# A change to a kernel

A Trainium2 kernel in raw Bass. Each change is traced through the code before it is run; then its result is given, and at the end why.

## The inputs

From the reference program:

~~~python
D_MODEL = 1024
BATCH = 1
SEQ = 256
DEPTH = 2
N_MIXERS = 2
N_SSM_LAYERS = (DEPTH + 1) // 2
N_ATTN_LAYERS = DEPTH // 2
SSM_WIDTH = D_MODEL
SSM_GROUP = 16
SSM_GROUPS = SSM_WIDTH // SSM_GROUP
SSM_STATE = 64
DT_MIN = 1e-3
DT_MAX = 1e-1
HEAD_DIM = 128
N_HEADS = D_MODEL // HEAD_DIM
ATTN_WIDTH = N_HEADS * HEAD_DIM
ROT_DIM = HEAD_DIM // 4
ROPE_THETA = 500000.0
MOBA_BLOCK = 256
MOBA_TOPK = 3
Q_CHUNK = 128
NORM_EPS = 1e-6
MLA_HEADS = 8
MLA_NOPE = 64
MLA_ROPE = 32
MLA_V = 64
MLA_Q_RANK = 256
MLA_KV_RANK = 128
Q_BLOCK = 128
CONV_CH = 512
CONV_WIDTH = 31
RET_HEADS = 4
RET_DK = 128
RET_DV = 256
RET_CHUNK = 128
FFN_HIDDEN = -(-8 * D_MODEL // (3 * 256)) * 256
N_BRANCH = 3
ROPE_BASE = 10000.0
EPS = 1e-6
IN_SPLITS = (MLA_Q_RANK, MLA_KV_RANK, MLA_ROPE, 2 * CONV_CH,
             RET_HEADS * RET_DK, RET_HEADS * RET_DK, RET_HEADS * RET_DV, RET_HEADS * RET_DV,
             N_BRANCH * D_MODEL)
_drawn_inputs = setup_inputs
def setup_inputs(seed=0):
    out = dict(first_inputs(seed))
    for name, value in second_inputs(seed + 1).items():
        if name != "x":
            out[name + "_2"] = value
    return out
def setup_inputs(seed=0):
    import zlib
    import numpy as np
    out = dict(_drawn_inputs(seed))
    spreads = {}
    factors = {'norm_g': 3.538,
     'ssm_a_re': 43.493,
     'ssm_b_glu': 8.0,
     'attn_q_gain': 8.0,
     'attn_k_gain': 8.0,
     'ln_ffn_post_2': 16.783,
     'mla_q_norm_2': 21.819,
     'mla_kv_norm_2': 8.0,
     'conv_ln_g_2': 22.512,
     'conv_ln_b_2': 23.856,
     'ret_gn_g_2': 27.552,
     'ln_mix_post_2': 8.0,
     'ln_ffn_pre_2': 3.658,
     'conv_b_dw_2': 8.0,
     'ret_decay_logits_2': 29.72}
    for name, (base, spread) in spreads.items():
        noise = np.random.default_rng([zlib.crc32(name.encode()), seed]).standard_normal(out[name].shape)
        drawn = base * np.exp(spread * noise) if base else spread * noise
        out[name] = __import__('jax').numpy.asarray(drawn.astype(out[name].dtype))
    for name, factor in factors.items():
        out[name] = (out[name] * factor).astype(out[name].dtype)
    return out
~~~

## The kernel

This version passes the check below. Parts that the changes do not touch are left out, as marked.

~~~python
import math
from contextlib import ExitStack
import numpy as np
import concourse.bass as bass
from concourse import mybir
F32 = mybir.dt.float32
F32R = mybir.dt.float32r
I32 = mybir.dt.int32
ALU = mybir.AluOpType
ACT = mybir.ActivationFunctionType
AX = mybir.AxisListType.X
P = 128
SEQ = 256
TT = SEQ // P
D = 1024
DT = D // P
EPS = 1e-6
GROUPS, GROUP, STATE = 64, 16, 64
SUB = 8
NSUB = SEQ // SUB
Q = GROUPS // 2
PARTS = 4
PQ = Q // PARTS
PCOLS = D // PARTS
JB = P // NSUB
GB = GROUPS // PARTS // JB
HEADS, HD = 8, 128
ROT = HD // 4
DEPTH2 = 2
MLA_H, NOPE, ROPE, MV = 8, 64, 32, 64
MQK = NOPE + ROPE
QR, KVR = 256, 128
CONV, TAPS = 512, 31
PAD = TAPS // 2
RH, RDK, RDV = 4, 128, 256
HID = 2816
HT = HID // P
# ... lines 38 to 114 left out
def build(nc, stream, consts, x_in, ssm_ab, ssm_ldt, ssm_bc, rows, qk_gain, positions, decay, conv_p, lat_gain, out):
    table, slots, _ = weight_plan()
    NS = len(slots)
    u_scr = nc.dram_tensor("u_scratch", [SEQ, D], F32, kind="Internal").ap()
    y_scr = nc.dram_tensor("y_scratch", [SEQ, D], F32, kind="Internal").ap()
    ctx = ExitStack()
    with ctx:
        def sb(name, shape, dt=F32, scope=None):
            return (scope or ctx).enter_context(nc.sbuf_tensor(name, shape, dt))
        def sem(name):
            return ctx.enter_context(nc.semaphore(name))
# ... lines 126 to 128 left out
        cst = sb("consts", [P, N_CONST])
# ... lines 130 to 137 stand in the diff
        minus_half = sb("minus_half", [P, 16])
        lg = sb("log_gamma", [P, 16])
        lgw = sb("log_gamma_work", [P, 6, 16])
        rcs = sb("ret_cos_sin", [P, 2, TT, RDK // 2])
# ... lines 142 to 147 stand in the diff
            ab = sb("ssm_ab", [P, 2, Q], F32, s1)
            pdt = sb("ssm_dt", [P, Q], F32, s1)
            par = sb("ssm_par", [P, 20, Q], F32, s1)
# ... lines 151 to 170 stand in the diff
            ev = sb("turn_step", [P, 4, Q], F32, s1)
            yT = hT
        with ExitStack() as s2:
# ... lines 174 to 190 left out
        with ExitStack() as s4:
# ... lines 192 to 204 left out
            gat = sb("gates_T", [P, 3, TT, D], F32, s4)
            with ExitStack() as s5:
                cT = sb("lat_T", [P, TT, QR + KVR + ROPE], F32, s5)
                cnT = sb("lat_norm_T", [P, TT, QR + KVR], F32, s5)
# ... lines 209 to 222 left out
        tp = [ctx.enter_context(nc.psum_tensor(f"turned{i}", [P, 512], F32)) for i in range(2)]
        mx = [ctx.enter_context(nc.psum_tensor(f"mixed{i}", [P, 512], F32)) for i in range(2)]
        consts_in, x_ld, ssm_in = sem("consts_in"), sem("x_in"), sem("ssm_in")
# ... lines 226 to 228 left out
        slot_used = sem("slots_used")
# ... lines 230 to 232 left out
        mixed = sem("mixed_ready")
# ... lines 234 to 236 left out
        rows_normed = sem("rows_normed")
# ... lines 238 to 248 left out
        toeplitz_zero = sem("toeplitz_zero")
        b_mats_made = sem("b_mats_made")
# ... lines 251 to 256 stand in the diff
        u_ordered = sem("u_ordered")
        u_groups_copied = sem("u_groups_copied")
        state_terms_read = sem("state_terms_read")
        states_made = sem("states_made")
        y_copied = sem("y_copied")
        gelu_in = sem("gelu_in")
        gelu_tanh_made = sem("gelu_tanh_made")
        gelu_made = sem("gelu_made")
# ... lines 265 to 267 left out
        glu_rows = sem("glu_rows")
# ... lines 269 to 276 left out
        attn_rows = sem("attn_rows")
# ... lines 278 to 282 left out
        outs_scaled = sem("outs_scaled")
# ... lines 284 to 286 left out
        lat_rows = sem("lat_rows")
# ... lines 288 to 316 left out
        ret_rows = sem("ret_rows")
# ... lines 318 to 321 left out
        merged = sem("merged")
# ... lines 323 to 327 left out
        ffn_tanh = sem("ffn_tanh")
# ... lines 329 to 335 stand in the diff
        qk_gain_in = sem("qk_gain_in")
        layer_params_in = sem("layer_params_in")
        out_stored = sem("out_stored")
        dve_steps = sem("dve_steps")
        pool_steps = sem("pool_steps")
        u_stored = [sem(f"u_stored{i}") for i in range(2)]
        mix_at, turn_at = {}, {}
# ... lines 343 to 399 left out
        def _(pe):
# ... lines 401 to 403 left out
            def f_tiles(chunk):
                if ".uq." in chunk:
                    return c_hi, c_lo, 0
                if ".ukv." in chunk:
                    return c_hi, c_lo, QR // P
                if ".down." in chunk:
# ... lines 410 to 416 stand in the diff
                    s = slots[pos]
                    c = table[s["chunk"]]
                    par, w = c["index"] % 2, s["width"]
                    hi, lo, k0 = f_tiles(s["chunk"])
                    first, last = pos == c["first"], pos == c["first"] + c["n"] - 1
                    pe.wait_ge(lo_made, pos + 1)
                    for t in range(TT):
                        if first and acc_user[par]:
                            who, value = reader_of(acc_user[par], t)
                            pe.wait_ge(who, value)
                        for kk in range(s["nk"]):
                            k = k0 + s["k"] + kk
                            wh = w_hi[:, pos % R, kk * w:(kk + 1) * w]
                            wl = w_lo[:, pos % R, kk * w:(kk + 1) * w]
                            xh, xl = (f[:, k, t * P:(t + 1) * P] for f in (hi, lo))
                            o = acc[par][t][:, 0:w]
                            pe.matmul(o, xh, wh, start=first and kk == 0, stop=False)
                            pe.matmul(o, xl, wh, start=False, stop=False)
                            i = pe.matmul(o, xh, wl, start=False, stop=last and kk == s["nk"] - 1)
                    i.then_inc(slot_used, 1)
                    acc_user[par] = s["chunk"]
                    pos += 1
            def mix(name, who, value):
                n = len(mix_at)
                mix_at[name] = (n, pos)
                if mix_user[n % 2]:
                    pe.wait_ge(mix_user[n % 2][0], mix_user[n % 2][1])
                mix_user[n % 2] = (who, value)
                return mx[n % 2]
            def turn(name, ktiles, src, ready, feeds=False):
                for k in range(0, ktiles, 2):
                    n = len(turn_at)
                    turn_at[f"{name}.{k // 2}"] = (n, pos)
# ... lines 450 to 456 stand in the diff
                    i.then_inc(turned, 1)
                    if feeds and k >= 4:
                        run(1)
                if feeds:
                    for back in range(min(2, ktiles // 2) - 1, -1, -1):
                        pe.wait_ge(turned_lo, len(turn_at) - back)
                        run(1)
            def split_made():
                pe.wait_ge(turned_lo, len(turn_at))
# ... lines 466 to 473 stand in the diff
                    b = mix(f"ssm{qd}.taps{e}", taps_copied, 2 * qd + e + 1)
                    rowsel = slice(64 * e, 64 * e + 64)
                    for q in range(PQ):
                        o = b[:, q * GROUP:(q + 1) * GROUP]
                        pe.matmul(o, bm[rowsel, 0, q, :], bc[rowsel, 2, :, PQ * qd + q], start=True, stop=False)
                        i = pe.matmul(o, bm[rowsel, 1, q, :], bc[rowsel, 3, :, PQ * qd + q], start=False, stop=True)
                    i.then_inc(mixed, 1)
                for n in range(4):
                    b = mix(f"ssm{qd}.bt{n}", b_T_copied, 4 * qd + n + 1)
                    for k in range(4):
# ... lines 484 to 491 stand in the diff
                    i = pe.transpose(b[:, g * P:(g + 1) * P], uo[:, g, :, :].rearrange("p m c -> p (m c)"), ident)
                i.then_inc(mixed, 1)
                pe.wait_ge(b_T_copied, 4 * (qd + 1))
                pe.wait_ge(u_groups_copied, qd + 1)
                b = mix(f"ssm{qd}.b", state_terms_read, qd + 1)
                for j in range(JB):
                    for g in range(GB):
# ... lines 499 to 516 stand in the diff
                for e in range(2):
                    rowsel = slice(64 * e, 64 * e + 64)
# ... lines 519 to 536 stand in the diff
                    nonlocal spare
# ... lines 538 to 540 left out
                for i in range(n_heads + 1):
# ... lines 542 to 565 left out
                    if i > 0:
# ... lines 567 to 573 left out
                        x.then_inc(mixed, 1)
            pe.wait_ge(attn_qk_roped, 8)
# ... lines 576 to 587 stand in the diff
                for n in range(2):
                    b = mix(f"L{l}.cin{n}", conv_in, 2 * l + n + 1)
# ... lines 590 to 593 left out
                    x.then_inc(mixed, 1)
# ... lines 595 to 608 left out
                for h in range(RH + 1):
                    if h < RH:
# ... lines 611 to 615 left out
                        x.then_inc(mixed, 1)
                    if h > 0:
                        pe.wait_ge(ret_scores, RH * l + h)
                        b = mix(f"L{l}.ro{h - 1}", ret_o_copied, RH * l + h)
                        for n in range(TT):
                            for m in range(TT):
                                x = pe.matmul(b[:, n * RDV:(n + 1) * RDV], r_s[:, (h - 1) % 2, m, n * P:(n + 1) * P],
# ... lines 623 to 629 stand in the diff
                    for k in range(4):
                        x = pe.transpose(b[:, k * P:(k + 1) * P], cacc[:, k, t * P:(t + 1) * P], ident)
                    x.then_inc(mixed, 1)
# ... lines 633 to 635 left out
                for n in range(2):
# ... lines 637 to 640 left out
                            x = pe.transpose(b[:, kk * SEQ + t * P:kk * SEQ + (t + 1) * P], gt[:, t, k * P:(k + 1) * P], ident)
# ... lines 642 to 664 stand in the diff
                sp.dma_start(pdt[64 * e:64 * e + 64, :], ssm_ldt[e, :].partition_broadcast(STATE)).then_inc(ssm_in, 16)
            sp.dma_start(posi[:, :], positions).then_inc(ssm_in, 16)
            sp.dma_start(cst[:, :], consts).then_inc(consts_in, 16)
            for s, d in enumerate(slots):
                n = d["nk"] * d["width"]
                if s >= R:
# ... lines 671 to 676 stand in the diff
        @block.scalar
        def _(act):
            pos = 0
            def make_hi(s):
                n = slots[s]["nk"] * slots[s]["width"]
                act.wait_ge(raw_in[s % R], 16 * (s // R + 1))
                if s >= R:
                    act.wait_ge(slot_used, s - R + 1)
                act.activation(w_hi[:, s % R, 0:n], raw[:, s % R, 0:n], ACT.Copy).then_inc(hi_made, 1)
            splits = splitter(make_hi)
            def take(name):
                n, p = mix_at[name]
                splits(p + R - 1)
                act.wait_ge(mixed, n + 1)
                return mx[n % 2]
            def run(n):
                nonlocal pos
                for name, end in chunks_ending(pos, pos + n):
                    splits(end + R - 1)
                    evac(name)
                pos += n
            def turn_hi(name, dst, ktiles, scale=1.0, k0=0):
                for k in range(0, ktiles, 2):
                    n, p = turn_at[f"{name}.{k // 2}"]
                    splits(p + R - 1)
                    act.wait_ge(turned, n + 1)
                    nk = min(2, ktiles - k)
                    act.activation(dst[:, k0 + k:k0 + k + nk, :], tp[n % 2][:, 0:nk * SEQ].rearrange("p (k t) -> p k t", t=SEQ),
                                   ACT.Copy, scale=scale).then_inc(turned_hi, 1)
# ... lines 706 to 717 left out
            def evac(name):
# ... lines 719 to 730 left out
                for t, b in enumerate(banks_of(act, name)):
# ... lines 732 to 773 left out
                    elif kind == "ffn.":
                        n = HT * l + 2 * i + t
                        if n >= 4:
                            act.wait_ge(ffn_rows, n - 3)
                        act.activation(ft[:, i % 2, t, :], b[:, 0:FCH], ACT.Tanh, scale=0.5).then_inc(ffn_tanh, 1)
            square_sums("hn", x_ld, 16, 0)
            act.wait_ge(ssm_in, 64)
# ... lines 781 to 783 left out
            act.wait_ge(angles, 1)
# ... lines 785 to 792 stand in the diff
                    if qd > 0:
                        act.wait_ge(toeplitz_in, 16 * SUB * qd)
# ... lines 795 to 813 stand in the diff
                        col = (2 * g + e) * GROUP
                        x = act.activation(yk[:, :, col:col + GROUP], b[:, g * P:(g + 1) * P].rearrange("p (l c) -> p l c", c=GROUP), ACT.Copy)
                    x.then_inc(y_copied, 1)
                act.wait_ge(y_copied, 2 * qd + 2)
                for j in range(JB):
                    col = qd * PCOLS + j * GB * GROUP
                    act.dma_start(y_scr[:, col:col + GB * GROUP].rearrange("(k l) d -> k l d", l=SUB),
                                  yk[32 * j:32 * j + 32, :, :]).then_inc(y_stored, 16)
# ... lines 822 to 841 stand in the diff
            turn_hi("yg", f_hi, DT, 0.125)
            run(8)
            square_sums("h1", x_updated, 3)
            turn_hi("h1", f_hi, DT)
            run(16)
            def heads(tag, n_heads, dk, qk, probs, probs_t, stt, base, masked, spare, per_gap):
# ... lines 848 to 852 left out
                for i in range(n_heads + 1):
# ... lines 854 to 861 left out
                    if i < n_heads:
                        b = take(f"{tag}.s{i}")
                        act.wait_ge(max_found, base + i + 1)
                        for t in range(TT):
                            src, col, scale = ((a_s[:, i % 2, t, :], t, 1.0) if masked else
# ... lines 867 to 925 left out
        def _(dve):
# ... lines 927 to 936 left out
            def take(name):
                n, p = mix_at[name]
                splits(p + R - 1)
                dve.wait_ge(mixed, n + 1)
                return mx[n % 2]
            def run(n):
                nonlocal pos
                for name, end in chunks_ending(pos, pos + n):
                    splits(end + R - 1)
                    evac(name)
                pos += n
            def turn_lo(name, hi, lo, ktiles, scale=1.0, k0=0):
                for k in range(0, ktiles, 2):
                    n, p = turn_at[f"{name}.{k // 2}"]
                    splits(p + R - 1)
                    dve.wait_ge(turned_hi, n + 1)
                    nk = min(2, ktiles - k)
                    dve.scalar_tensor_tensor(out=lo[:, k0 + k:k0 + k + nk, :].rearrange("p k t -> p (k t)"),
                                             in0=tp[n % 2][:, 0:nk * SEQ], scalar=scale,
                                             in1=hi[:, k0 + k:k0 + k + nk, :].rearrange("p k t -> p (k t)").bitcast(F32),
                                             op0=ALU.mult, op1=ALU.subtract).then_inc(turned_lo, 1)
            def stt(o, a, s, b, op0=ALU.mult, op1=ALU.mult):
                return dve.scalar_tensor_tensor(out=o, in0=a, scalar=s, in1=b, op0=op0, op1=op1)
            def tt(o, a, b, op):
                return dve.tensor_tensor(o, a, b, op)
# ... lines 962 to 978 left out
            def evac(name):
# ... lines 980 to 1040 left out
                if kind == "glu." and name[0] != "L":
                    for t in range(TT):
                        dve.wait_ge(glu_tanh, 2 * i + t + 1)
                        stt(yT[:, t, cols], junk[:, 512 * t:512 * (t + 1)], 1.0, yT[:, t, cols], ALU.add).then_inc(glu_rows_half, 1)
                        dve.wait_ge(glu_rows_half, 2 * i + t + 1)
                        tt(yT[:, t, cols], yT[:, t, cols], zT[:, t, cols], ALU.mult).then_inc(glu_rows, 1)
# ... lines 1047 to 1053 stand in the diff
            ang = flat[:, 0:N_ANG]
            turns_w, cos_w, sin_w = (flat[:, k * N_ANG:(k + 1) * N_ANG] for k in (1, 2, 3))
# ... lines 1056 to 1059 left out
            tt(ang[:, 0:Q], li, pdt[:, :], ALU.mult).then_inc(dve_steps, count())
# ... lines 1061 to 1067 left out
            for w, quarter in ((sin_w, 0.0), (cos_w, 0.25)):
# ... lines 1069 to 1078 left out
                if quarter:
                    ts(w, w, math.pi / 2, None, ALU.add).then_inc(dve_steps, count())
                    dve.wait_ge(dve_steps, count.n)
                last = ts(w, w, PI_IN, -PI_IN, ALU.min, ALU.max)
                if not quarter:
# ... lines 1084 to 1091 stand in the diff
            dve.tensor_copy(rcs[:, :, :, :].rearrange("p a t n -> p a (t n)"), both[:, :, Q:Q + RDK]).then_inc(dve_steps, count())
            dve.tensor_copy(mcs[:, :, :, :].rearrange("p a t n -> p a (t n)"), both[:, :, Q + RDK:N_ANG]).then_inc(dve_steps, count())
            dve.tensor_copy(par[:, 3:5, :], both[:, :, 0:Q]).then_inc(dve_steps, count())
# ... lines 1095 to 1130 left out
            for o, a, b, op in ((f_r, lr, li, ALU.add), (f_i, li, lr, ALU.subtract)):
# ... lines 1132 to 1135 left out
                dve.wait_ge(dve_steps, count.n)
                tt(o, t1, rden, ALU.mult).then_inc(dve_steps, count())
# ... lines 1138 to 1158 stand in the diff
                    if n == 1:
# ... lines 1160 to 1168 stand in the diff
                        i.then_inc(dve_steps, count())
            def scan_states(qd):
                b = take(f"ssm{qd}.b")
                dve.wait_ge(turns_made, 1)
                q0 = PQ * qd
                ec, es = (turn[:, c, q0:q0 + PQ, :] for c in range(2))
                br, bi = (b[:, c * PQ * NSUB:(c + 1) * PQ * NSUB].rearrange("p (q k) -> p q k", k=NSUB) for c in range(2))
                s0, s1_, s2__, s3_ = (sw[:, c, :, :] for c in range(4))
# ... lines 1177 to 1185 left out
                for o, x in ((s1_, s0), (s3_, s2__)):
                    dve.tensor_tensor_scan(f2(o), f2(rho[:, q0:q0 + PQ, :]), f2(x), 0.0, ALU.mult, ALU.add).then_inc(dve_steps, count())
                dve.wait_ge(dve_steps, count.n)
                if qd > 1:
                    dve.wait_ge(gelu_made, qd - 1)
                g0, g1 = (gw[:, t, :].rearrange("p (q k) -> p q k", k=NSUB) for t in range(2))
                tt(s0, s1_, ec, ALU.mult).then_inc(dve_steps, count())
                tt(s2__, s3_, es, ALU.mult).then_inc(dve_steps, count())
# ... lines 1194 to 1204 stand in the diff
                cols = slice(qd * PCOLS, (qd + 1) * PCOLS)
                y, u, gg = yT[:, :, cols], uT[:, :, cols], gw[:, :, :]
                dve.wait_ge(states_made, min(qd + 2, PARTS))
                if qd > 0:
                    dve.wait_ge(gelu_made, qd)
                tt(gg, u, g[:, cols].unsqueeze(1).broadcast_to([P, TT, PCOLS]), ALU.mult).then_inc(dve_steps, count())
# ... lines 1211 to 1217 left out
                tt(gg, gg, y, ALU.mult).then_inc(gelu_in, 1)
# ... lines 1219 to 1232 stand in the diff
            turn_lo("yg", f_hi, f_lo, DT, 0.125)
            run(8)
            def qk_norm_rope(i):
# ... lines 1236 to 1254 left out
                for t in range(TT):
                    cs = [cst[:, c + t * half:c + (t + 1) * half].unsqueeze(1).broadcast_to([P, 4, half]) for c in (C_COS1, C_SIN1)]
                    x1, x2 = v[t][:, :, 0:half], v[t][:, :, half:ROT]
# ... lines 1258 to 1505 left out
        def _(pool):
            count = Count()
            def tt(o, a, b, op):
                return pool.tensor_tensor(o, a, b, op)
# ... lines 1510 to 1532 left out
            pool.memset(turn[:, 1, :, 0:1], 0.0).then_inc(pool_steps, count())
            pool.tensor_copy(v[:, 0:2, :], u8).then_inc(pool_steps, count())
            pool.tensor_copy(rho[:, :, :], par[:, 12, :].unsqueeze(2).broadcast_to([P, Q, NSUB])).then_inc(pool_steps, count())
# ... lines 1536 to 1538 left out
            while n < NSUB:
# ... lines 1540 to 1546 stand in the diff
                    pool.wait_ge(pool_steps, count.n)
                    tt(turn[:, o, :, n:2 * n], w0, w1, op).then_inc(pool_steps, count())
                    pool.wait_ge(pool_steps, count.n)
                if 2 * n < NSUB:
# ... lines 1551 to 1554 left out
                    tt(v[:, 0, :], v[:, 2, :], v[:, 3, :], ALU.subtract).then_inc(pool_steps, count())
                    pool.tensor_scalar(v[:, 1, :], w0[:, :, 0:1].rearrange("p q k -> p (q k)"), 2.0, None, ALU.mult).then_inc(pool_steps, count())
                    pool.wait_ge(pool_steps, count.n)
# ... lines 1558 to 1569 stand in the diff
                        pool.wait_ge(pool_steps, count.n - 1)
                    elif qd > 0:
                        pool.wait_ge(c_mats_made, qd)
                    tt(tmp2[:, :, :, :], pi, x1, ALU.mult).then_inc(pool_steps, count())
                    pool.wait_ge(pool_steps, count.n)
                    i = tt(o[n], o[n], tmp2[:, :, :, :], op)
                    if n == 1:
# ... lines 1577 to 1604 stand in the diff
            pool.wait_ge(rows_normed, 4)
# ... lines 1606 to 1662 left out
        lat, conv = QR + KVR + ROPE, 2 * CONV
# ... lines 1664 to 1724 left out
~~~

## The check

Each version is built for the chip and then run in the instruction-level simulator with its race detector on. The run must end, and the outputs must be finite and agree with the reference within bounds. A version can fail by a data race, a semaphore race, a deadlock, NaN or inf, wrong values, a read of memory that it has not written, or a refusal by the build. The simulator fills memory that was never written with NaN and refuses most reads of bytes that still belong to an earlier tile. The race detector takes semaphore waits and drains, with what follows from them, as order. Queue order serves between TensorE's matmuls and transposes, except in the row-tile case below; on another engine it does not order a compute instruction's write after an earlier compute instruction's read, whatever the distance. It also counts as data races, when nothing orders them, two engines on one PSUM bank and 32-partition quadrant, reads included; two matmuls from different row tiles of one tiling mode into one bank and quadrant; and two Pool instructions in which different Q7 cores both read or both write the same 16 partitions, the cores being counted from each operand's start partition. A wait on an engine's compute instruction covers its earlier compute instructions. Most reads of SBUF or PSUM bytes last written under another tensor's name are refused, padding included.

## Change 1, to the kernel above

~~~diff
--- before.py
+++ after.py
@@ -130,8 +130,6 @@
         ident = cst[:, C_ID:C_ID + P]
         xT = sb("x_T", [P, TT, D])
         hT = sb("h_T", [P, TT, D])
-        f_hi = sb("act_F_hi", [P, DT, SEQ], F32R)
-        f_lo = sb("act_F_lo", [P, DT, SEQ], F32R)
         gains = sb("gains", [P, 2, D])
         junk = sb("junk", [P, D])
         stat = sb("stat", [P, 256])
@@ -142,6 +140,13 @@
         mcs = sb("mla_cos_sin", [P, 2, TT, ROPE // 2])
         posf = sb("positions_f", [P, TT])
         posi = sb("positions_i", [P, TT], I32)
+        with ExitStack() as s0:
+            f0_hi = sb("hn_F_hi", [P, DT, SEQ], F32R, s0)
+            f0_lo = sb("hn_F_lo", [P, DT, SEQ], F32R, s0)
+        with ExitStack() as s0:
+            mm = sb("toeplitz", [P, 2, SUB, PCOLS], F32, s0)
+        f_hi = sb("act_F_hi", [P, DT, SEQ], F32R)
+        f_lo = sb("act_F_lo", [P, DT, SEQ], F32R)
         with ExitStack() as s1:
             uT = sb("u_T", [P, TT, D], F32, s1)
             zT = sb("z_T", [P, TT, D], F32, s1)
@@ -151,20 +156,17 @@
             pw = sb("powers", [P, 2, SUB + 1, Q], F32, s1)
             pwb = sb("powers_reversed", [P, 2, SUB, Q], F32, s1)
             bc = sb("ssm_bc", [P, 4, GROUP, Q], F32, s1)
-            fb = sb("ssm_fb", [P, 2, GROUP, Q], F32, s1)
             turn = sb("turns", [P, 2, Q, NSUB], F32, s1)
             rho = sb("decays", [P, Q, NSUB], F32, s1)
             bm = sb("b_mats", [P, 2, PQ, SUB * GROUP], F32, s1)
-            cm = sb("c_mats", [P, 2, PQ, SUB * GROUP], F32, s1)
-            tmp = sb("mat_tmp", [P, PQ, SUB, GROUP], F32, s1)
+            cm = sb("c_mats", [P, 2, 2, PQ, SUB * GROUP], F32, s1)
             bt = sb("b_mats_T", [P, 2, PQ, P], F32, s1)
             kts = sb("taps_T", [P, PQ, 2, GROUP], F32, s1)
-            mm = sb("toeplitz", [P, SUB, PCOLS], F32, s1)
-            uk = sb("u_sub", [P, SUB, GB * GROUP], F32, s1)
+            uk = sb("u_sub", [P, 2, SUB, GB * GROUP], F32, s1)
             uo = sb("u_by_group", [P, GB, SUB, GROUP], F32, s1)
-            ug = sb("u_groups", [P, GB, P], F32, s1)
+            ug = sb("u_groups", [P, 2, GB, P], F32, s1)
             sw = sb("scan_work", [P, 4, PQ, NSUB], F32, s1)
-            st = sb("states", [P, 2, PQ, NSUB], F32, s1)
+            st = sb("states", [P, 2, 2, PQ, NSUB], F32, s1)
             yk = sb("y_sub", [P, SUB, GB * GROUP], F32, s1)
             gw = sb("gelu_work", [P, TT, PCOLS], F32, s1)
             tmp2 = sb("c_mat_tmp", [P, PQ, SUB, GROUP], F32, s1)
@@ -251,6 +253,7 @@
         c_mats_made = sem("c_mats_made")
         taps_copied = sem("taps_copied")
         b_T_copied = sem("b_T_copied")
+        y_ready = sem("y_ready")
         u_copied = sem("u_copied")
         z_tanh = sem("z_tanh")
         z_silu = sem("z_silu")
@@ -329,7 +332,7 @@
         ffn_rows = sem("ffn_rows")
         decay_in = sem("decay_in")
         ssm_mats_in = sem("ssm_mats_in")
-        u_sub_in = sem("u_sub_in")
+        u_sub_in = [sem(f"u_sub_in{i}") for i in range(2)]
         toeplitz_in = sem("toeplitz_in")
         y_stored = sem("y_stored")
         y_in = sem("y_in")
@@ -410,7 +413,7 @@
                     return h2_hi, h2_lo, 0
                 if ".conv_o." in chunk:
                     return f_hi, f_lo, 4
-                return f_hi, f_lo, 0
+                return (f0_hi, f0_lo, 0) if chunk.startswith("ssm_in") else (f_hi, f_lo, 0)
             def run(n):
                 nonlocal pos
                 for _ in range(n):
@@ -450,7 +453,7 @@
                     if n >= 2:
                         pe.wait_ge(turned_lo, n - 1)
                     for t in range(TT):
-                        who, value = ready(t)
+                        who, value = ready(t, k)
                         pe.wait_ge(who, value)
                         for kk in range(min(2, ktiles - k)):
                             i = pe.transpose(tp[n % 2][:, kk * SEQ + t * P:kk * SEQ + (t + 1) * P], src(t, k + kk), ident)
@@ -466,8 +469,8 @@
             def tiles_of(tensor):
                 return lambda t, k: tensor[:, t, k * P:(k + 1) * P]
             pe.wait_ge(consts_in, 16)
-            turn("hn", DT, tiles_of(hT), lambda t: (rows_normed, t + 1), True)
-            run(4)
+            turn("hn", DT, tiles_of(hT), lambda t, k: (rows_normed, t + 1), True)
+            run(12)
             def taps_and_turned_b(qd):
                 pe.wait_ge(b_mats_made, qd + 1)
                 for e in range(2):
@@ -484,8 +487,7 @@
                         c, q = divmod(4 * n + k, PQ)
                         i = pe.transpose(b[:, k * P:(k + 1) * P], bm[:, c, q, :], ident)
                     i.then_inc(mixed, 1)
-            taps_and_turned_b(0)
-            for qd in range(PARTS):
+            def state_terms(qd):
                 pe.wait_ge(u_ordered, qd + 1)
                 b = mix(f"ssm{qd}.u", u_groups_copied, qd + 1)
                 for g in range(GB):
@@ -499,18 +501,19 @@
                         q, e = 2 * j + g // 2, g % 2
                         for c in range(2):
                             i = pe.matmul(b[64 * e:64 * e + 64, (c * PQ + q) * NSUB:(c * PQ + q + 1) * NSUB],
-                                          bt[:, c, q, 64 * e:64 * e + 64], ug[:, g, j * NSUB:(j + 1) * NSUB],
+                                          bt[:, c, q, 64 * e:64 * e + 64], ug[:, qd % 2, g, j * NSUB:(j + 1) * NSUB],
                                           start=True, stop=True, skip_group_check=True)
                 i.then_inc(mixed, 1)
-                run(2)
+            def outputs(qd):
                 pe.wait_ge(toeplitz_in, 16 * SUB * (qd + 1))
-                banks = [mix(f"ssm{qd}.y{e}", y_copied, 2 * qd + e + 1) for e in range(2)]
                 for e in range(2):
+                    if qd > 0:
+                        pe.wait_ge(y_copied, 2 * qd - 1 + e)
                     for j in range(JB):
                         for g in range(e, GB, 2):
                             col = (GB * j + g) * GROUP
-                            o = banks[e][32 * j:32 * j + 32, (g // 2) * P:(g // 2 + 1) * P]
-                            pe.matmul(o, ug[:, g, j * NSUB:(j + 1) * NSUB], mm[:, :, col:col + GROUP],
+                            o = tp[e][32 * j:32 * j + 32, (g // 2) * P:(g // 2 + 1) * P]
+                            pe.matmul(o, ug[:, qd % 2, g, j * NSUB:(j + 1) * NSUB], mm[:, qd % 2, :, col:col + GROUP],
                                       start=(g == e), stop=False, skip_group_check=True)
                 pe.wait_ge(states_made, qd + 1)
                 pe.wait_ge(c_mats_made, qd + 1)
@@ -519,18 +522,24 @@
                     for j in range(JB):
                         for g in range(e, GB, 2):
                             q = 2 * j + g // 2
-                            o = banks[e][32 * j:32 * j + 32, (g // 2) * P:(g // 2 + 1) * P]
+                            o = tp[e][32 * j:32 * j + 32, (g // 2) * P:(g // 2 + 1) * P]
                             for c in range(2):
-                                i = pe.matmul(o, st[rowsel, c, q, :], cm[rowsel, c, q, :], start=False,
+                                i = pe.matmul(o, st[rowsel, qd % 2, c, q, :], cm[rowsel, qd % 2, c, q, :], start=False,
                                               stop=(c == 1), skip_group_check=True)
-                    i.then_inc(mixed, 1)
+                    i.then_inc(y_ready, 1)
+            taps_and_turned_b(0)
+            state_terms(0)
+            for qd in range(PARTS):
                 if qd + 1 < PARTS:
                     taps_and_turned_b(qd + 1)
-            turn("y", DT, tiles_of(yT), lambda t: (gelu_made, PARTS), True)
+                    state_terms(qd + 1)
+                outputs(qd)
+            pe.wait_ge(y_copied, 2 * PARTS)
+            turn("y", DT, tiles_of(yT), lambda t, k: (gelu_made, k // 2 + 1), True)
             run(4)
-            turn("yg", DT, tiles_of(yT), lambda t: (glu_rows, 2 + t + 1), True)
+            turn("yg", DT, tiles_of(yT), lambda t, k: (glu_rows, 2 * (k // 4) + t + 1), True)
             run(4)
-            turn("h1", DT, tiles_of(hT), lambda t: (rows_normed, 2 + t + 1), True)
+            turn("h1", DT, tiles_of(hT), lambda t, k: (rows_normed, 2 + t + 1), True)
             run(12)
             def heads(tag, n_heads, dk, dv, src_q, src_k, src_v, qk, probs, probs_t, base, masked, v_ready, spare, per_gap):
                 def fill_gap():
@@ -576,12 +585,12 @@
             heads("attn", HEADS, HD, HD, lambda t, h: qT[:, t, h * HD:(h + 1) * HD],
                   lambda t, h: kT[:, t, h * HD:(h + 1) * HD], lambda t, h: vT[:, t, h * HD:(h + 1) * HD],
                   a_qk, a_p, a_pt, 0, True, lambda h: 2 * (h // 4) + 2, 16, 1)
-            turn("attn_o", DT, tiles_of(hT), lambda t: (attn_rows, t + 1), True)
+            turn("attn_o", DT, tiles_of(hT), lambda t, k: (attn_rows, t + 1), True)
             run(4)
             for l in range(DEPTH2):
-                turn(f"L{l}.h", DT, tiles_of(hT), lambda t: (rows_normed, 4 + 4 * l + t + 1), True)
+                turn(f"L{l}.h", DT, tiles_of(hT), lambda t, k: (rows_normed, 4 + 4 * l + t + 1), True)
                 run(8)
-                turn(f"L{l}.lat", 3, tiles_of(cnT), lambda t: (lat_rows, 2 * l + t + 1))
+                turn(f"L{l}.lat", 3, tiles_of(cnT), lambda t, k: (lat_rows, 2 * l + t + 1))
                 split_made()
                 run(12)
                 pe.wait_ge(conv_glu_rows, TT * (l + 1))
@@ -623,7 +632,7 @@
                                               rv[:, m, (h - 1) * RDV:h * RDV], start=(m == 0), stop=(m == TT - 1))
                         x.then_inc(mixed, 1)
                 turn(f"L{l}.mo", 4, lambda t, k: mo[:, t, 2 * k:2 * k + 2, :].rearrange("p h d -> p (h d)"),
-                     lambda t: (outs_scaled, 2 * (HEADS + MLA_H * (l + 1))))
+                     lambda t, k: (outs_scaled, 2 * (HEADS + MLA_H * (l + 1))))
                 pe.wait_ge(conv_summed, l + 1)
                 for t in range(TT):
                     b = mix(f"L{l}.cback{t}", conv_normed, 2 * l + t + 1)
@@ -642,23 +651,31 @@
                     x.then_inc(mixed, 1)
                 pe.wait_ge(conv_split, l + 1)
                 run(4)
-                turn(f"L{l}.ro", DT, tiles_of(hT), lambda t: (ret_rows, 2 * l + t + 1), True)
+                turn(f"L{l}.ro", DT, tiles_of(hT), lambda t, k: (ret_rows, 2 * l + t + 1), True)
                 run(4)
-                turn(f"L{l}.merged", DT, lambda t, k: gat[:, 0, t, k * P:(k + 1) * P], lambda t: (merged, 4 * (l + 1)), True)
+                turn(f"L{l}.merged", DT, lambda t, k: gat[:, 0, t, k * P:(k + 1) * P], lambda t, k: (merged, 4 * l + 2 * (k // 4) + t + 1), True)
                 run(4)
-                turn(f"L{l}.h2", DT, tiles_of(hT), lambda t: (rows_normed, 6 + 4 * l + t + 1), True)
+                turn(f"L{l}.h2", DT, tiles_of(hT), lambda t, k: (rows_normed, 6 + 4 * l + t + 1), True)
                 for c in range(HT // 2 + 1):
                     if 0 < c < HT // 2:
                         run(4)
                     if c > 0:
                         turn(f"L{l}.hid{c - 1}", 2, lambda t, k: fh[:, (c - 1) % 2, t, k * P:(k + 1) * P],
-                             lambda t: (ffn_rows, HT * l + 2 * c - 1 + t))
+                             lambda t, k: (ffn_rows, HT * l + 2 * c - 1 + t))
                 run(10)
                 split_made()
                 run(12)
             assert pos == NS, (pos, NS)
         @block.sync
         def _(sp):
+            def load_u(qd):
+                sp.wait_ge(u_stored[qd // 2], 16 * TT)
+                if qd > 1:
+                    sp.wait_ge(u_ordered, qd - 1)
+                for j in range(JB):
+                    col = qd * PCOLS + j * GB * GROUP
+                    sp.dma_start(uk[32 * j:32 * j + 32, qd % 2, :, :],
+                                   u_scr[:, col:col + GB * GROUP].rearrange("(k m) d -> k m d", m=SUB)).then_inc(u_sub_in[qd % 2], 16)
             sp.dma_start(xT[:, :, :], x_in).then_inc(x_ld, 16)
             sp.dma_start(ab[:, :, :], ssm_ab).then_inc(ssm_in, 16)
             for e in range(2):
@@ -671,6 +688,17 @@
                     sp.wait_ge(lo_made, s - R + 1)
                 src = stream[d["off"]:d["off"] + P * n].rearrange("(p n) -> p n", p=P)
                 sp.dma_start(raw[:, s % R, 0:n], src).then_inc(raw_in[s % R], 16)
+                if s == 9:
+                    for qd in range(2):
+                        load_u(qd)
+                if s == 18:
+                    for qd in range(2, PARTS):
+                        load_u(qd)
+                    for qd in range(PARTS):
+                        sp.wait_ge(y_stored, 16 * JB * (qd + 1))
+                        cols = slice(qd * PCOLS, (qd + 1) * PCOLS)
+                        for t in range(TT):
+                            sp.dma_start(yT[:, t, cols], y_scr[t * P:(t + 1) * P, cols]).then_inc(y_in, 16)
             sp.wait_ge(x_normed, 4 * DEPTH2)
             sp.dma_start(out, xT[:, :, :]).then_inc(out_stored, 16)
             sp.wait_ge(out_stored, 16)
@@ -785,8 +813,8 @@
             flat = sw[:, :, :, :].rearrange("p a q k -> p (a q k)")
             act.activation(flat[:, 2 * N_ANG:4 * N_ANG], flat[:, 2 * N_ANG:4 * N_ANG], ACT.Sin).then_inc(sines, 1)
             splits(R - 1)
-            turn_hi("hn", f_hi, DT)
-            run(8)
+            turn_hi("hn", f0_hi, DT)
+            run(16)
             def taps_and_turned_b(qd):
                 for e in range(2):
                     b = take(f"ssm{qd}.taps{e}")
@@ -795,19 +823,20 @@
                     act.activation(kts[:, :, e, :], b[:, 0:PQ * GROUP].rearrange("p (q c) -> p q c", c=GROUP),
                                    ACT.Copy).then_inc(taps_copied, 1)
                 act.wait_ge(taps_copied, 2 * qd + 2)
-                if qd > 0:
-                    act.wait_ge(mixed, mix_at[f"ssm{qd - 1}.y1"][0] + 1)
+                if qd > 1:
+                    act.wait_ge(y_ready, 2 * qd - 2)
                 act.wait_ge(toeplitz_zero, 1)
                 taps = kts[:, :, :, :].rearrange("p q e c -> p (q e c)")
                 for s in range(SUB):
-                    act.dma_start(mm[0:GROUP * (s + 1), s, :], taps[GROUP * (SUB - 1 - s):P, :]).then_inc(toeplitz_in, 16)
+                    act.dma_start(mm[0:GROUP * (s + 1), qd % 2, s, :], taps[GROUP * (SUB - 1 - s):P, :]).then_inc(toeplitz_in, 16)
                 for n in range(4):
                     b = take(f"ssm{qd}.bt{n}")
                     act.activation(bt[:, n // 2, 4 * (n % 2):4 * (n % 2) + 4, :], b[:, :].rearrange("p (q c) -> p q c", c=P),
                                    ACT.Copy).then_inc(b_T_copied, 1)
             def y_out(qd):
                 for e in range(2):
-                    b = take(f"ssm{qd}.y{e}")
+                    act.wait_ge(y_ready, 2 * qd + e + 1)
+                    b = tp[e]
                     if qd > 0:
                         act.wait_ge(y_stored, 16 * JB * qd)
                     for g in range(GB // 2):
@@ -822,20 +851,24 @@
             def gelu_tanh(qd):
                 act.wait_ge(gelu_in, qd + 1)
                 act.activation(gw[:, :, :], gw[:, :, :], ACT.Tanh, scale=math.sqrt(2.0 / math.pi)).then_inc(gelu_tanh_made, 1)
-            taps_and_turned_b(0)
-            for qd in range(PARTS):
-                act.wait_ge(u_sub_in, 16 * JB * (qd + 1))
+            def u_groups(qd):
+                act.wait_ge(u_sub_in[qd % 2], 16 * JB * (qd // 2 + 1))
                 if qd > 0:
                     act.wait_ge(mixed, mix_at[f"ssm{qd - 1}.u"][0] + 1)
-                act.activation(uo[:, :, :, :], uk[:, :, :].rearrange("p m (g c) -> p g m c", c=GROUP), ACT.Copy).then_inc(u_ordered, 1)
+                act.activation(uo[:, :, :, :], uk[:, qd % 2, :, :].rearrange("p m (g c) -> p g m c", c=GROUP), ACT.Copy).then_inc(u_ordered, 1)
                 b = take(f"ssm{qd}.u")
-                act.activation(ug[:, :, :], b[:, :].rearrange("p (g k) -> p g k", k=P), ACT.Copy).then_inc(u_groups_copied, 1)
+                if qd > 1:
+                    act.wait_ge(y_ready, 2 * qd - 2)
+                act.activation(ug[:, qd % 2, :, :], b[:, :].rearrange("p (g k) -> p g k", k=P), ACT.Copy).then_inc(u_groups_copied, 1)
+            taps_and_turned_b(0)
+            u_groups(0)
+            for qd in range(PARTS):
+                if qd + 1 < PARTS:
+                    taps_and_turned_b(qd + 1)
+                    u_groups(qd + 1)
                 if qd > 0:
                     gelu_tanh(qd - 1)
-                run(2)
                 y_out(qd)
-                if qd + 1 < PARTS:
-                    taps_and_turned_b(qd + 1)
             gelu_tanh(PARTS - 1)
             turn_hi("y", f_hi, DT, 0.5)
             run(8)
@@ -1047,7 +1080,7 @@
             dve.memset(minus_half[:, :], -0.5).then_inc(minus_half_set, 1)
             dve.memset(pw[:, 0, 0, :], 1.0).then_inc(dve_steps, count())
             dve.memset(pw[:, 1, 0, :], 0.0).then_inc(dve_steps, count())
-            dve.memset(st[:, :, :, 0:1], 0.0).then_inc(dve_steps, count())
+            dve.memset(st[:, :, :, :, 0:1], 0.0).then_inc(dve_steps, count())
             dve.wait_ge(consts_in, 16)
             dve.wait_ge(ssm_in, 64)
             flat = sw[:, :, :, :].rearrange("p a q k -> p (a q k)")
@@ -1084,8 +1117,7 @@
                     last.then_inc(dve_steps, count())
             last.then_inc(angles, 1)
             apply_norm(0, "norm0")
-            turn_lo("hn", f_hi, f_lo, DT)
-            dve.memset(mm[:, :, :], 0.0).then_inc(toeplitz_zero, 1)
+            turn_lo("hn", f0_hi, f0_lo, DT)
             dve.wait_ge(sines, 1)
             dve.wait_ge(ssm_mag, 1)
             both = flat[:, 2 * N_ANG:4 * N_ANG].rearrange("p (a n) -> p a n", a=2)
@@ -1138,21 +1170,24 @@
                 dve.wait_ge(dve_steps, count.n)
             dve.wait_ge(ssm_mats_in, 16)
             fbb = [f.unsqueeze(1).broadcast_to([P, GROUP, Q]) for f in (f_r, f_i)]
-            w = [junk[:, 0:512].rearrange("p (c q) -> p c q", q=Q), junk[:, 512:1024].rearrange("p (c q) -> p c q", q=Q)]
-            for o, b0, b1, op in ((fb[:, 0, :, :], 0, 1, ALU.subtract), (fb[:, 1, :, :], 1, 0, ALU.add)):
-                tt(w[0], bc[:, b0, :, :], fbb[0], ALU.mult).then_inc(dve_steps, count())
-                tt(w[1], bc[:, b1, :, :], fbb[1], ALU.mult).then_inc(dve_steps, count())
-                dve.wait_ge(dve_steps, count.n)
-                tt(o, w[0], w[1], op).then_inc(dve_steps, count())
-                dve.wait_ge(dve_steps, count.n)
+            w = [x[:, n:n + 512].rearrange("p (c q) -> p c q", q=Q) for x in (junk, flat) for n in (0, 512)]
+            tt(w[0], bc[:, 0, :, :], fbb[0], ALU.mult).then_inc(dve_steps, count())
+            tt(w[1], bc[:, 1, :, :], fbb[1], ALU.mult).then_inc(dve_steps, count())
+            tt(w[2], bc[:, 1, :, :], fbb[0], ALU.mult).then_inc(dve_steps, count())
+            tt(w[3], bc[:, 0, :, :], fbb[1], ALU.mult).then_inc(dve_steps, count())
+            dve.wait_ge(dve_steps, count.n)
+            tt(bc[:, 0, :, :], w[0], w[1], ALU.subtract).then_inc(dve_steps, count())
+            tt(bc[:, 1, :, :], w[2], w[3], ALU.add).then_inc(dve_steps, count())
+            dve.wait_ge(dve_steps, count.n)
             ts(bc[:, 3, :, :], bc[:, 3, :, :], -1.0, None, ALU.mult).then_inc(c_negated, 1)
             dve.wait_ge(c_negated, 1)
             def b_mats(qd):
                 if qd > 0:
                     dve.wait_ge(mixed, mix_at[f"ssm{qd - 1}.bt3"][0] + 1)
                 q0 = PQ * qd
+                tmp = junk[:, :].rearrange("p (q m c) -> p q m c", m=SUB, c=GROUP)
                 pr, pi = (pwb[:, c, :, q0:q0 + PQ].rearrange("p m q -> p q m").unsqueeze(3).broadcast_to([P, PQ, SUB, GROUP]) for c in range(2))
-                fr, fi = (fb[:, c, :, q0:q0 + PQ].rearrange("p c q -> p q c").unsqueeze(2).broadcast_to([P, PQ, SUB, GROUP]) for c in range(2))
+                fr, fi = (bc[:, c, :, q0:q0 + PQ].rearrange("p c q -> p q c").unsqueeze(2).broadcast_to([P, PQ, SUB, GROUP]) for c in range(2))
                 o = [bm[:, c, :, :].rearrange("p q (m c) -> p q m c", c=GROUP) for c in range(2)]
                 for n, (x0, x1, op) in enumerate(((fr, fi, ALU.subtract), (fi, fr, ALU.add))):
                     tt(o[n], pr, x0, ALU.mult).then_inc(dve_steps, count())
@@ -1160,9 +1195,9 @@
                         dve.wait_ge(dve_steps, count.n - 1)
                     elif qd > 0:
                         dve.wait_ge(b_mats_made, qd)
-                    tt(tmp[:, :, :, :], pi, x1, ALU.mult).then_inc(dve_steps, count())
+                    tt(tmp, pi, x1, ALU.mult).then_inc(dve_steps, count())
                     dve.wait_ge(dve_steps, count.n)
-                    i = tt(o[n], o[n], tmp[:, :, :, :], op)
+                    i = tt(o[n], o[n], tmp, op)
                     if n == 1:
                         i.then_inc(b_mats_made, 1)
                     else:
@@ -1194,11 +1229,11 @@
                 tt(g0, s3_, ec, ALU.mult).then_inc(dve_steps, count())
                 tt(g1, s1_, es, ALU.mult).then_inc(dve_steps, count())
                 dve.wait_ge(dve_steps, count.n)
-                if qd > 0:
-                    dve.wait_ge(mixed, mix_at[f"ssm{qd - 1}.y1"][0] + 1)
+                if qd > 1:
+                    dve.wait_ge(y_ready, 2 * qd - 2)
                 n = NSUB - 1
-                tt(st[:, 0, :, 1:], s0[:, :, 0:n], s2__[:, :, 0:n], ALU.subtract).then_inc(dve_steps, count())
-                tt(st[:, 1, :, 1:], g0[:, :, 0:n], g1[:, :, 0:n], ALU.add).then_inc(states_made, 1)
+                tt(st[:, qd % 2, 0, :, 1:], s0[:, :, 0:n], s2__[:, :, 0:n], ALU.subtract).then_inc(dve_steps, count())
+                tt(st[:, qd % 2, 1, :, 1:], g0[:, :, 0:n], g1[:, :, 0:n], ALU.add).then_inc(states_made, 1)
             def gelu(qd):
                 dve.wait_ge(y_in, 16 * TT * (qd + 1))
                 g = gain_row(dve, "d_skip")
@@ -1219,14 +1254,16 @@
                 dve.wait_ge(gelu_tanh_made, qd + 1)
                 stt(y, gg, 1.0, y, ALU.add).then_inc(gelu_made, 1)
             b_mats(0)
-            run(8)
+            run(16)
+            dve.wait_ge(slot_used, 16)
+            dve.memset(mm[:, :, :, :], 0.0).then_inc(toeplitz_zero, 1)
+            b_mats(1)
             for qd in range(PARTS):
                 scan_states(qd)
-                if qd + 1 < PARTS:
-                    b_mats(qd + 1)
+                if qd + 2 < PARTS:
+                    b_mats(qd + 2)
                 if qd > 0:
                     gelu(qd - 1)
-                run(2)
             gelu(PARTS - 1)
             turn_lo("y", f_hi, f_lo, DT, 0.5)
             run(8)
@@ -1540,7 +1577,7 @@
                 a_r, a_i = (turn[:, c, :, 0:n] for c in range(2))
                 b_r, b_i = (v[:, c, :].unsqueeze(2).broadcast_to([P, Q, n]) for c in range(2))
                 w0, w1 = (x[:, 0:Q * n].rearrange("p (q k) -> p q k", k=n) for x in (
-                    cm[:, 0, :, :].rearrange("p q n -> p (q n)"), cm[:, 1, :, :].rearrange("p q n -> p (q n)")))
+                    cm[:, 0, 0, :, :].rearrange("p q n -> p (q n)"), cm[:, 0, 1, :, :].rearrange("p q n -> p (q n)")))
                 for o, x, y, op in ((0, b_r, b_i, ALU.subtract), (1, b_i, b_r, ALU.add)):
                     tt(w0, a_r, x, ALU.mult).then_inc(pool_steps, count())
                     tt(w1, a_i, y, ALU.mult).then_inc(pool_steps, count())
@@ -1558,12 +1595,12 @@
                 n *= 2
             pool.memset(ev[:, 3, 0:1], 0.0).then_inc(turns_made, 1)
             def c_mats(qd):
-                if qd > 0:
-                    pool.wait_ge(mixed, mix_at[f"ssm{qd - 1}.y1"][0] + 1)
+                if qd > 1:
+                    pool.wait_ge(y_ready, 2 * qd - 2)
                 q0 = PQ * qd
                 pr, pi = (pw[:, c, 1:SUB + 1, q0:q0 + PQ].rearrange("p m q -> p q m").unsqueeze(3).broadcast_to([P, PQ, SUB, GROUP]) for c in range(2))
                 cr, ci = (bc[:, c, :, q0:q0 + PQ].rearrange("p c q -> p q c").unsqueeze(2).broadcast_to([P, PQ, SUB, GROUP]) for c in (2, 3))
-                o = [cm[:, c, :, :].rearrange("p q (m c) -> p q m c", c=GROUP) for c in range(2)]
+                o = [cm[:, qd % 2, c, :, :].rearrange("p q (m c) -> p q m c", c=GROUP) for c in range(2)]
                 for n, (x0, x1, op) in enumerate(((cr, ci, ALU.add), (ci, cr, ALU.subtract))):
                     tt(o[n], pr, x0, ALU.mult).then_inc(pool_steps, count())
                     if n == 1:
@@ -1577,28 +1614,12 @@
                         i.then_inc(c_mats_made, 1)
                     else:
                         i.then_inc(pool_steps, count())
-            def load_u(qd):
-                pool.wait_ge(u_stored[qd // 2], 16 * TT)
-                if qd > 0:
-                    pool.wait_ge(u_ordered, qd)
-                for j in range(JB):
-                    col = qd * PCOLS + j * GB * GROUP
-                    pool.dma_start(uk[32 * j:32 * j + 32, :, :],
-                                   u_scr[:, col:col + GB * GROUP].rearrange("(k m) d -> k m d", m=SUB)).then_inc(u_sub_in, 16)
             pool.wait_ge(c_negated, 1)
             pool.wait_ge(powers_made, 1)
             c_mats(0)
-            load_u(0)
             load_gain(2)
-            for qd in range(PARTS):
-                if qd + 1 < PARTS:
-                    load_u(qd + 1)
-                pool.wait_ge(y_stored, 16 * JB * (qd + 1))
-                for t in range(TT):
-                    cols = slice(qd * PCOLS, (qd + 1) * PCOLS)
-                    pool.dma_start(yT[:, t, cols], y_scr[t * P:(t + 1) * P, cols]).then_inc(y_in, 16)
-                if qd + 1 < PARTS:
-                    c_mats(qd + 1)
+            for qd in range(1, PARTS):
+                c_mats(qd)
             load_gain(3)
             load_gain(4)
             roots_of_norm(1)
~~~

### Trace

1. Hunks in order.
- f_hi and f_lo move; f0_hi/f0_lo, mm and f_hi/f_lo share one 16 KiB range through closed scopes.
- fb and tmp go; cm, mm, uk, ug and st get two halves; y_ready is added; u_sub_in becomes a pair.
- ssm_in chunks read f0; `ready` takes k.
- PE order becomes taps/b, state_terms, outputs; y moves from mx to tp[e].
- SP takes load_u and the y loads at s == 9 and s == 18.
- ACT runs 16 slots first, then has u_groups.
- DVE: mm zeroed after `slot_used` 16; fb goes into bc through junk and flat; b_mats runs one quarter further ahead.
- Pool: cm halves; load_u and the y loads leave.

2. Shared range. f_hi is 8·256·4 = 8192 B, so each pair is 16384 B; mm is 2·8·256·4 = 16384 B. The ranges coincide. Does mm overwrite f0 too soon? PE runs slots: `turn("hn", ..., True)` gives 2 at k=4,6 and 2 after, then `run(12)`, total 16. `dve.wait_ge(slot_used, 16)` precedes the memset. The turn_lo reads of f0_hi are covered by PE's `turned_lo` 3 and 4. Both halves are memset before any DMA, since ACT waits `toeplitz_zero`. The old run(8) plus four run(2) also made 16.

3. Does f_hi overwrite mm while PE reads it? turn_hi("y") waits `turned` for a transpose that PE issues after outputs(3). The Trainium skill's TensorE page has matmuls completing in program order, so the increment covers the mm reads. The toeplitz DMAs are covered by PE's toeplitz_in wait. The y turn writes each tile pair of f_hi and f_lo before the glu slot that reads it. This closes.

4. kts is single, and toeplitz DMAs for quarter 1 go out before outputs(0). Can increments mix? `if qd > 0: act.wait_ge(toeplitz_in, 16 * SUB * qd)` stands before the kts write. At qd=1 ACT holds until 128, so only quarter 0 can meet PE's 128. Quarter 2 follows 256. This line closes both the kts overwrite and the count.

5. mm, ug, st and cm halves. Quarter 2 reuses half 0 under `y_ready` ≥ 2·2−2 = 2, which is the end of outputs(0); quarter 3 needs 4, the end of outputs(1). All four writers carry it. Single bt: ACT's copy at qd=1 takes ssm1.bt0, whose transposes come after state_terms(0) on PE. bm: b_mats waits bt3 of the previous quarter. uo: `mixed` of the previous u.

6. tp as output banks. For qd=0 there is no y_copied wait; the hn turn ended with turned_lo 4, so both banks were read. qd=1: e=0 waits 1, e=1 waits 2, matching one increment per (qd,e). qd=3: 5 and 6. Before turn y, 8. Row tiles: tp[e] gets only st rows 64e, so two row tiles of one mode never meet in it. `start=(g == e)` clears per quadrant j, then g+2 overwrites its own columns.

7. mx numbering: ssm0 takes 0 to 7 (taps, bt, u, b), ssm1 8 to 15. n=9 waits the user of n=7, state_terms_read 1, from scan_states(0). DVE order is b_mats(0), run(16), memset, b_mats(1), scan 0. PE's taps(1) needs b_mats_made 2, which is already issued by then. No cycle.

8. Middle trip. DVE: b_mats(2), scan 1, b_mats(3) waiting mixed 22, then gelu(0). PE reaches 22 in taps(2) after outputs(0), which needs ACT's u_groups(1), states_made 1 and c_mats 1. taps(2) needs state_terms_read 2, given by scan 1, and ACT copies made before `gelu_tanh(0)`. ACT then waits gelu_in 1, which DVE gives after y_in 32; SP gives that after y_out(0), earlier on ACT. Last trip: scan 2, gelu(1), scan 3, gelu(2), gelu(3); from DVE, PE's taps(3) needs only state_terms_read 3 and b_mats_made 4. It runs through.

9. SP stall. At s == 9 SP waits u_stored[0], needing chunk 0 (slots 0 to 3) with splits up to 4+R−1. At s == 18 it holds until all y_stored. Meanwhile ACT and DVE ask splits(16+R−1). With R = 4 and an exclusive bound this is slot 18, exactly loaded. R and splitter are in left-out lines; with that bound a larger R would block, but no printed line shows one.

10. Semaphore counts of DMAs. The DMA page warns that two transfers in flight on one semaphore can fill each other's count. u_sub_in[0]: load_u(2) follows u_ordered 1, itself after the 64 wait; [1] likewise by u_ordered 2. y_in: quarter 1's loads follow y_out(1), which follows gelu_tanh(0), which follows DVE's wait for 32. y_stored: ACT waits 64·qd before the next stores. No mixing.

11. junk as tmp, flat as w[2], w[3]. w spans 512+512 of sw's 4·8·32 = 1024. `both` has been copied out with dve_steps waits between. `dve.wait_ge(dve_steps, count.n)` separates the w writes, the bc writes and b_mats. Within b_mats, `b_mats_made, qd` guards tmp. The next junk user printed is glu, behind DVE's y turn; z evacuation, if it used junk, sits between b_mats(0) and b_mats(1) through lo_made and DVE's run(16).

12. gw and sw between scans: b_mats(2) puts later dve_steps waits after scan 0; before scan 3, gelu(1) waits `states_made` 3. gelu(0) waits states_made 2, after scan 1's reads of gw. Closed.

13. Pool: c_mats(1) writes cm half 1, while the turn scratch used half 0 and was waited on; tmp2 is guarded by `c_mats_made, qd`. load_gain(3) now has no y_stored wait before it. The old wait at quarter 3 came before gelu(3) read d_skip, so it never protected that row; load_gain's own wait is left out.

14. Finer ready lambdas. gelu_made k//2+1 matches 256-column quarters. glu_rows goes 2i+t+1 with 512 columns, i = k//4: printed. merged assumes the same order; its increments are left out.

15. Operands and space. The st memset has free dims 2,2,8,1, with uniform step 32. SBUF in s1: −4 −4 −8 +8 +2 +2 +2 = −2 KiB. PSUM is unchanged.

16. Weighing: no printed line yields a race or a cycle. The riskiest new access is mm over f0's bytes, closed by `dve.wait_ge(slot_used, 16)`; the kts reuse is closed by the toeplitz_in wait. The remaining doubts are R against s == 18 (a hang) and the order of merged (a race). The forecast is a pass.

Verdict before the run: it passes the check (chance of passing: 77 in 100).

### Result

The version passed the check.

## Why change 1 passed

A near version failed with a semaphore race:

~~~text
SemaphoreRace: Activation (I-8066) waits for semaphore $213 u_sub_in >= 192, which can be met by SP (I-7133) (incremented it to 144), SP (I-7134) (incremented it to 160), SP (I-7135) (incremented it to 176), SP (I-7136) (incremented it to 192) and also by SP (I-7139) (incremented it to 208), SP (I-7140) (incremented it to 224), SP (I-7141) (incremented it to 240), SP (I-7142) (incremented it to 256): on hardware the wait may pass after either.
~~~

From that version to this one:

~~~diff
--- before.py
+++ after.py
@@ -333,5 +333,5 @@
         decay_in = sem("decay_in")
         ssm_mats_in = sem("ssm_mats_in")
-        u_sub_in = sem("u_sub_in")
+        u_sub_in = [sem(f"u_sub_in{i}") for i in range(2)]
         toeplitz_in = sem("toeplitz_in")
         y_stored = sem("y_stored")
@@ -676,5 +676,5 @@
                     col = qd * PCOLS + j * GB * GROUP
                     sp.dma_start(uk[32 * j:32 * j + 32, qd % 2, :, :],
-                                   u_scr[:, col:col + GB * GROUP].rearrange("(k m) d -> k m d", m=SUB)).then_inc(u_sub_in, 16)
+                                   u_scr[:, col:col + GB * GROUP].rearrange("(k m) d -> k m d", m=SUB)).then_inc(u_sub_in[qd % 2], 16)
             sp.dma_start(xT[:, :, :], x_in).then_inc(x_ld, 16)
             sp.dma_start(ab[:, :, :], ssm_ab).then_inc(ssm_in, 16)
@@ -853,5 +853,5 @@
                 act.activation(gw[:, :, :], gw[:, :, :], ACT.Tanh, scale=math.sqrt(2.0 / math.pi)).then_inc(gelu_tanh_made, 1)
             def u_groups(qd):
-                act.wait_ge(u_sub_in, 16 * JB * (qd + 1))
+                act.wait_ge(u_sub_in[qd % 2], 16 * JB * (qd // 2 + 1))
                 if qd > 0:
                     act.wait_ge(mixed, mix_at[f"ssm{qd - 1}.u"][0] + 1)
~~~

The change doubles `uk`, so besides its wait on `u_stored`, `load_u(qd)` now waits only `sp.wait_ge(u_ordered, qd - 1)`, and only for `qd > 1`. Two quarters' loads can therefore be in flight at once: quarters 0 and 1 at `s == 9`, and quarter 3's beside quarter 2's, since quarter 3 needs only `u_ordered` 2.

With one semaphore the near version failed there. Its message has Activation waiting for `u_sub_in >= 192`, the third quarter's count at 64 per quarter, and lists two sets of four SP increments that can meet it: those reaching 144 to 192 and those reaching 208 to 256. With `JB` = 4 these are quarters 2 and 3, four DMAs of 16 each.

The passing version gives each half its own semaphore: `then_inc(u_sub_in[qd % 2], 16)`, with ACT waiting `16 * JB * (qd // 2 + 1)`. Within one semaphore, quarter `qd`'s loads follow `u_ordered` reaching `qd - 1`, and ACT makes that increment only after its own wait for quarter `qd - 2`. So no later load can fill an earlier count.

The rule comes from the message, and the Trainium skill's DMA page agrees: two DMAs in flight on one semaphore can satisfy a wait early, hence one semaphore per in-flight slot. The simulator's pass settles nothing about the chip.

The trace in hindsight. Step 10 decided it: it cited the DMA warning and showed that each half's second load follows ACT's wait for its first.

Step 6 is brief in "tp[e] gets only st rows 64e, so two row tiles of one mode never meet in it": the `ug`/`mm` matmuls also write tp[e]. They span all 128 rows, so they have one row tile, and the 64-row `st` matmuls into tp[e] use only `rowsel` of that e. The conclusion holds.

Step 15 says "uniform step 32" for the `st` memset. With NSUB = 32 and one column kept, dims 2, 2, 8 step 512, 256 and 32, which is uniform once merged, so that stands.

Step 9 rested on a guessed R and the unseen splitter, step 14 on left-out `merged` increments, step 13 on `load_gain`'s unseen wait. The pass settles the hang at `s == 18` and the `merged` order for the simulator only.

To carry over. When a buffer filled by DMA is doubled so that a second load may start before the first has landed and before it is waited for, check that the wait for the first load's count cannot also be met by the second's increments: here each half has its own completion semaphore, and every load on it follows the wait for the previous one or that one's counted increments.
